# A change to a kernel

A Trainium2 kernel in raw Bass. Each change is traced through the code before it is run; then its result is given, and at the end why.

## The inputs

From the reference program:

~~~python
D_MODEL = 1024
BATCH = 1
SEQ = 256
DEPTH = 1
RET_WIDTH = D_MODEL
RET_HEADS = 8
RET_HEAD_DIM = RET_WIDTH // RET_HEADS
RET_CHUNK = 128
ROPE_BASE = 10000.0
LRU_WIDTH = D_MODEL
LRU_BLOCKS = 8
LRU_BLOCK_DIM = LRU_WIDTH // LRU_BLOCKS
LRU_C = 8.0
CONV_WIDTH = 4
MIX_WIDTH = RET_WIDTH + LRU_WIDTH
IN_SPLITS = (RET_WIDTH, 2 * RET_WIDTH, 3 * RET_WIDTH, 4 * RET_WIDTH, 4 * RET_WIDTH + LRU_WIDTH)
IN_WIDTH = 4 * RET_WIDTH + 2 * LRU_WIDTH
NORM_EPS = 1e-6
DEPTH_2 = 2
CTX_LEN = 256
GRID_W = 64
N_BRANCH = 3
BRANCH_W = D_MODEL // 2
HEAD_DIM = 64
ML_HEADS = 4
ML_HEAD_DIM = BRANCH_W // ML_HEADS
ML_CHUNK = 64
GQA_HEADS = BRANCH_W // HEAD_DIM
GQA_KV_HEADS = 2
GQA_GROUP = GQA_HEADS // GQA_KV_HEADS
NA_HEADS = BRANCH_W // HEAD_DIM
NA_WIN_R = 8
NA_WIN_C = 16
Q_BLOCK = 128
ROPE_THETA = 10000.0
FFN_DIM = ((8 * D_MODEL // 3 + 127) // 128) * 128
CONV_K = 3
EPS = 1e-6
IN_SPLITS_2 = tuple(sum(IN_SIZES[:i + 1]) for i in range(len(IN_SIZES) - 1))
def setup_inputs(seed=0):
    out = dict(first_inputs(seed))
    for name, value in second_inputs(seed + 1).items():
        if name != "x":
            out[name + "_2"] = value
    return out
def setup_inputs(seed=0):
    import zlib
    import numpy as np
    out = dict(_drawn_inputs(seed))
    spreads = {}
    factors = {'conv_b': 2.829,
     'gate_a_b': 34.225,
     'gate_x_b': 23.445,
     'g_post_ffn_2': 2.762,
     'g_ml_out_2': 3.097,
     'g_q_2': 8.0,
     'g_k_2': 8.0,
     'na_rpb_2': 25.557,
     'conv_b_2': 5.458}
    for name, (base, spread) in spreads.items():
        noise = np.random.default_rng([zlib.crc32(name.encode()), seed]).standard_normal(out[name].shape)
        drawn = base * np.exp(spread * noise) if base else spread * noise
        out[name] = jnp.asarray(drawn.astype(out[name].dtype))
    for name, factor in factors.items():
        out[name] = (out[name] * factor).astype(out[name].dtype)
    return out
~~~

## The kernel

This version passes the check below. Parts that the changes do not touch are left out, as marked.

~~~python
from contextlib import ExitStack
import numpy as np
import concourse.bass as bass
from concourse import mybir
F32 = mybir.dt.float32
F32R = mybir.dt.float32r
ACT = mybir.ActivationFunctionType
ALU = mybir.AluOpType
AX = mybir.AxisListType
P = 128
D = 1024
KD = D // P
T = 256
NT = T // P
TT = 2 * T
COLS = 512
KP = 2
RING = 4
RET_EVERY, RET_SKIP, GA_EVERY, ML_EVERY, GA_SKIP, GATE_EVERY = 4, 2, 1, 1, 6, 2
NA_EVERY, NA_SKIP = (2, 1.8), (18, 8)
MOD_BLOCKS = 6 * D // P
MOD_SLOTS, EARLY_MODS, EARLY_SLOTS = 2, 16, 4
BOTH_MODS = 2 * KD
EPS = 1e-6
HEADS = 8
MH = 4
AH = 8
HD = 64
BW = 512
FF = 2816
FB = FF // P
GRID = 64
WIN = 16
LAYERS = 2
NEG = -1e30
BIAS_SLOTS = 6
BIASES = 2 * AH
GATE_ROWS = 36
KV_COLS = 2 * P + 4 * MH
_VEC = [("norm_in_g", 8), ("conv_w", 32), ("conv_b", 8), ("gate_a_b", 8), ("gate_x_b", 8), ("lambda", 8)]
for _l in range(LAYERS):
    _VEC += [(f"b_mod{_l}", 48), (f"g_pre_mix{_l}", 8), (f"g_post_mix{_l}", 8), (f"g_pre_ffn{_l}", 8),
             (f"g_post_ffn{_l}", 8), (f"g_ml{_l}", 4), (f"ffn_w{_l}", 3 * 2 * FB), (f"ffn_b{_l}", 2 * FB),
             (f"i_bias{_l}", 1), (f"f_bias{_l}", 1)]
VAT, NV = {}, 0
for _n, _w in _VEC:
    VAT[_n] = NV
    NV += _w
_TAB = [("ident", 128), ("causal", 128), ("anticausal", 128), ("window", 64), ("rope_cos", 2 * HD),
        ("rope_sin", 2 * HD)]
TAT, NTAB = {}, 0
for _n, _w in _TAB:
    TAT[_n] = NTAB
    NTAB += _w
def ml_ranges(d, s, first):
    tiles = [t for t in range(first, 4) if ml_allowed(d, s, t)]
    out = []
    for t in tiles:
        if out and out[-1][1] == t * P:
            out[-1] = (out[-1][0], (t + 1) * P)
        else:
            out.append((t * P, (t + 1) * P))
    return out
def ml_allowed(d, s, t):
    if d == 0:
        return t >= s
    return s < 2 <= t or (s // 2 == t // 2 and s >= t)
def chunk(name, l, first, end, tiles=KD):
    return [(name, l, c, k) for c in range(first, end) for k in range(0, tiles, KP)]
def stream():
    out = chunk("w_in", 0, 0, 12)
    for first, end in ((KD, 2 * KD), (0, KD // 2), (KD // 2, KD)):
        for c in range(2):
            out += [("w_out", 0, c, k) for k in range(first, end, KP)]
    for l in range(LAYERS):
        out += chunk("w_in_2", l, 0, 9)
        out += chunk("w_in_2", l, 9, 11) + chunk("w_branch", l, 0, 2, BW // P)
        for b in (1, 2):
            for half in range(2):
                out += chunk("w_in_2", l, 9 + 2 * b + half, 10 + 2 * b + half)
                out += chunk("w_branch", l, 2 * b + half, 2 * b + half + 1, BW // P)
        out += chunk("w_out_2", l, 0, 2)
        out += chunk("w_up", l, 0, FB // 2)
        out += chunk("w_down", l, 0, 2, FB)
    return out
def piece(name, l, c):
    return stream().index((name, l, c, 0))
NPIECES = len(stream())
USED_COLS = [KV_COLS if name == "w_in_2" and c == 0 else COLS for name, _, c, _ in stream()]
FIRST_MERGE = stream().index(("w_in_2", 0, 9, 0))
WARM = 24
LAST_OUT = stream().index(("w_out", 0, 0, KD // 2))
FIRST_GA = stream().index(("w_in_2", 0, 3, 0))
FIRST_DOWN = stream().index(("w_down", 0, 0, 0))
FIRST_UP = stream().index(("w_up", 0, 0, 0))
def mod_after():
    at = [5, 6, 7, 9, 12, 15, 18, 21, 24, 27, 30, 34, 37, 40, 42, 44]
    at += [FIRST_GA + 7 + 3 * i // 4 for i in range(8)]
    at += [FIRST_MERGE + 4, FIRST_MERGE + 6]
    for first in (4, 12, 18, 24, 30):
        at += [FIRST_MERGE + first + 4 + 2 * i // 3 for i in range(6)]
    for c in range(FB // 2):
        at += [FIRST_UP + 4 * c + 5 + i for i in range(2 if c < 4 else 4)]
    at += [FIRST_DOWN + 4 + i for i in range(4)]
    return at
def mod_place(m):
    if m < EARLY_MODS:
        return m % EARLY_SLOTS, m // EARLY_SLOTS + 1, m - EARLY_SLOTS if m >= EARLY_SLOTS else None
    n = m - EARLY_MODS
    slot = n % MOD_SLOTS
    return slot, EARLY_MODS // EARLY_SLOTS + n // MOD_SLOTS + 1, m - MOD_SLOTS if n >= MOD_SLOTS else m - EARLY_SLOTS
def build(nc, wst, mods_in, c_in, x_in, ctx_in, vec_in, tab_in, rot_in, decay_in, gatew_in, rowg_in, gout_in, bias_in, out, plan,
          planning):
    es = ExitStack()
    base = (nc.sbuf_base + 31) // 32 * 32
    KB = 1024
    def sb(name, shape, at, dt=F32):
        return nc.alloc_sbuf_tensor_at(name, shape, dt, offset=base + int(at))
    resid = [sb("resid_c", [P, NT, D], 0), sb("resid_x", [P, NT, D], 8 * KB)]
    hT_hi = sb("hT_hi", [P, 2, KD, T], 16 * KB, F32R)
    hT_lo = sb("hT_lo", [P, 2, KD, T], 32 * KB, F32R)
    w_raw = sb("w_raw", [P, RING, KP * COLS], 48 * KB)
    w_hi = sb("w_hi", [P, RING, KP, COLS], 64 * KB, F32R)
    w_lo = sb("w_lo", [P, RING, KP, COLS], 80 * KB, F32R)
    R = 96 * KB
    C = R + 88.0625 * KB
    decay = sb("decay", [P, HEADS, T], 0)
    xT_hi = sb("xT_hi", [P, KD, T], 16 * KB, F32R)
    xT_lo = sb("xT_lo", [P, KD, T], 24 * KB, F32R)
    gatew = sb("gatew", [P, 2, HEADS, P], 32 * KB)
    xc = sb("xc", [P, HEADS, T], 40 * KB)
    mix_hi = sb("mix_hi", [P, 2 * KD, T], R, F32R)
    mix_lo = sb("mix_lo", [P, 2 * KD, T], R + 16 * KB, F32R)
    lru_r = sb("lru_r", [P, HEADS, T], R)
    lru_i = sb("lru_i", [P, HEADS, T], R + 16 * KB)
    qT = sb("qT", [P, HEADS, T], R + 32 * KB)
    kT = sb("kT", [P, HEADS, T], R + 40 * KB)
    v1 = sb("v1", [P, NT, D], R + 48 * KB)
    sg = sb("sg", [P, NT, D], R + 56 * KB)
    glT = sb("glT", [P, HEADS, T], R + 73 * KB)
    rot = sb("rot", [P, 2, T], R + 81 * KB)
    rot_tmp = sb("rot_tmp", [P, 2, T], R + 83 * KB)
    sT = sb("sT", [P, 2, 3 * P], R + 85 * KB)
    xn1 = sb("xn1", [P, NT, D], R + 32 * KB)
    mod_w3 = sb("mod_w3", [P, D], R + 68 * KB)
    gout_row = sb("gout_row", [P, D], R + 64 * KB)
    S = R
    ntmp_low = sb("ntmp_low", [P, 4, TT], S)
    o_mix = sb("o_mix", [P, 2 * NT, D], S)
    merged = sb("merged", [P, KD, TT], S)
    aq = sb("aq", [P, 2 * NT, BW], S)
    ak = sb("ak", [P, 2 * NT, P], S + 8 * KB)
    kdup = sb("kdup", [P, 2 * NT, 2 * P], S + 10 * KB)
    ml_w = sb("ml_w", [P, 2, 2 * NT, TT], S)
    mqT = sb("mqT", [P, MH, TT], R + 16 * KB)
    mkT = sb("mkT", [P, MH, TT], R + 24 * KB)
    mv = sb("mv", [P, 2 * NT, MH, P + 1], R + 32 * KB)
    zo = sb("zo", [P, 2 * NT, BW], R + 40.0625 * KB)
    gprob = sb("gprob", [P, 4, TT], R + 48.0625 * KB)
    ptmp = sb("ptmp", [P, 4, TT], R + 48.0625 * KB)
    gqT_hi = sb("gqT_hi", [P, 4, TT], R + 56.0625 * KB, F32R)
    y_ga = sb("y_ga", [P, 4, TT], R + 56.0625 * KB)
    gkT_hi = sb("gkT_hi", [P, 2, TT], R + 64.0625 * KB, F32R)
    gqT_lo = sb("gqT_lo", [P, 4, TT], R + 72.0625 * KB, F32R)
    gkT_lo = sb("gkT_lo", [P, 2, TT], R + 80.0625 * KB, F32R)
    av = sb("av", [P, 2 * NT, P], R + 68.0625 * KB)
    nqT_hi = sb("nqT_hi", [P, 4, TT], R + 64.0625 * KB, F32R)
    y_na = sb("y_na", [P, 4, TT], R + 64.0625 * KB)
    nkT_hi = sb("nkT_hi", [P, 4, TT], R + 72.0625 * KB, F32R)
    nkT_lo = sb("nkT_lo", [P, 4, TT], 0, F32R)
    nv = sb("nv", [P, 2 * NT, BW], R + 80.0625 * KB)
    junk_nv = sb("junk_nv", [P, D], R + 84.0625 * KB)
    mg_hi = sb("mg_hi", [P, 4, TT], R + 72.0625 * KB, F32R)
    mg_lo = sb("mg_lo", [P, 4, TT], R + 80.0625 * KB, F32R)
    yT_hi = sb("yT_hi", [P, 4, TT], R + 16 * KB, F32R)
    yT_lo = sb("yT_lo", [P, 4, TT], R + 24 * KB, F32R)
    nbias = sb("nbias", [P, BIAS_SLOTS, 4, GRID], R + 32 * KB)
    nprob = sb("nprob", [P, 4, TT], R + 40.0625 * KB)
    fT_hi = sb("fT_hi", [P, FB, TT], R, F32R)
    fT_lo = sb("fT_lo", [P, FB, TT], R + 44 * KB, F32R)
    o_ffn = [sb("o_ffn_c", [P, NT, D], 24 * KB), sb("o_ffn_x", [P, NT, D], 40 * KB)]
    at = [C]
# ... lines 183 to 200 left out
    att = small("att", [P, 4, 4])
# ... lines 202 to 213 left out
    bnst = sb("bnst", [P, 4, 8], rows_at + 128)
# ... lines 215 to 382 left out
    ret_var = Counter("ret_var")
# ... lines 384 to 396 left out
    signals = (acol_ready, blank_ready, gates_clear, gates_ready, ak_raw, ak_ready, aq_ready, bias_used, conv_done, conv_mid, conv_ready, exp_done,
# ... lines 398 to 401 left out
               qk_root, qk_ss, resid_ready, ret_hi, ret_root, ret_var, ret_y, root_ready, rows_ready, xT_hi_ready,
# ... lines 403 to 411 left out
    def take(pe, key, pool="rot"):
# ... lines 413 to 433 left out
        last = l == LAYERS - 1
# ... lines 435 to 451 left out
        def tell(self, counter, key):
            inc = counter.next(key)
            self.at = counter.name, counter.n
            return inc
# ... lines 456 to 459 left out
        def last(self):
            return by_name[self.at[0]], self.at[1]
        def mark(self, counter, key):
            plan[(counter.name, key)] = self.at
    A, W = Steps("act_chain"), Steps("dve_chain")
    with nc.Block() as block:
# ... lines 466 to 519 left out
        def _(pe):
# ... lines 521 to 605 left out
            def ret_out(h):
                pe.wait_ge(*drained_at(("rs", h)))
                ps = take(pe, ("ro", h), "ret")
# ... lines 609 to 612 left out
                mm.then_inc(*filled(("ro", h)))
# ... lines 614 to 958 left out
        def _(act):
# ... lines 960 to 970 left out
            def ahead(key):
                split_hi(plan.get(("filled", key), (0, 0, 0, 0))[3] + RING - 1)
# ... lines 973 to 1036 left out
            def ret_sqrt(h):
                ahead(("ro", h))
                act.wait_ge(*ret_var.at(h))
                a.activation(bnst[:, h % 2, 6:8], bnst[:, 2 + h % 2, 0:2], ACT.Sqrt).then_inc(*A.tell(ret_root, h))
# ... lines 1041 to 1176 left out
            for l in range(LAYERS):
# ... lines 1178 to 1205 left out
                def attention(kind, y, prob):
                    def exponential(h, t):
# ... lines 1208 to 1216 left out
                        a.activation(prob[:, prob_of(h, t), 0:keys(t)], psum((kind, "s", l, h, t))[:, 0:keys(t)], ACT.Exp,
                                     bias=att[:, h % 4, 0:1], accum_out=ss[:, 32 + t % 2 * AH + h:33 + t % 2 * AH + h])\
# ... lines 1219 to 1436 left out
        def _(dve):
            v = nc.vector
            lo_done = [0]
            def split_lo(upto):
                while lo_done[0] < min(upto, NPIECES):
                    p = lo_done[0]
                    dve.wait_ge(hi_ready, p + 1)
                    used = slice(0, USED_COLS[p])
                    v.tensor_tensor(w_lo[:, p % RING, :, used], w_raw[:, p % RING, :].rearrange("p (k n) -> p k n", k=KP)[:, :, used],
                                    w_hi[:, p % RING, :, used].bitcast(F32), ALU.subtract).then_inc(lo_ready, 1)
                    lo_done[0] += 1
            def ahead(key, more=0):
                split_lo(plan.get(("filled", key), (0, 0, 0, 0))[3] + RING - 1 + more)
            v.memset(onrm[:, 0, 0:P], 0.0).then_inc(*W.tell(blank_ready, 0))
            v.memset(zero[:], 0.0).then_inc(*W.next())
            v.memset(eps[:], EPS).then_inc(*W.tell(eps_ready, 0))
# ... lines 1453 to 1470 left out
                                           xT_hi[:, k, :].bitcast(F32), ALU.mult, ALU.subtract)\
                        .then_inc(*(W.drain(("xT", g)) if j else W.next()))
                W.mark(xT_ready, g)
            split_lo(RING)
            dve.wait_ge(*lam_ready.at(0))
            v.tensor_scalar(lam[:, 3, :], V("lambda", 0, HEADS), -1.0, 0.0, ALU.mult, ALU.max).then_inc(*W.next())
            dve.wait_ge(*W.last())
            v.tensor_tensor(lam[:, 2, :], lam[:, 2, :], lam[:, 3, :], ALU.add).then_inc(*W.next())
            dve.wait_ge(*W.last())
            v.tensor_scalar(lam[:, 0, :], lam[:, 2, :], -8.0, None, ALU.mult).then_inc(*W.next())
            v.tensor_scalar(lam[:, 1, :], lam[:, 2, :], -16.0, None, ALU.mult).then_inc(*W.tell(lam_scaled, 0))
            after = mod_after()
            def modulations():
                for m in range(LAYERS * MOD_BLOCKS):
                    l, j = divmod(m, MOD_BLOCKS)
                    sets = 2 if l == 0 or j < BOTH_MODS else 1
                    split_lo(after[m] - 1)
                    slot, count, _ = mod_place(m)
                    dve.wait_ge(mod_loaded[slot], 16 * count)
                    if m:
                        dve.wait_ge(mod_used, m)
                    for s in range(sets):
                        w = mod_slot[slot]
                        product = w if s == sets - 1 else junk_of_mod(m)
                        mm = v.scalar_tensor_tensor(product, w, 1.0, c_rows[:, s, :], ALU.mult, ALU.mult,
                                                    accum_out=modT[:, l, j, s:s + 1])
                        mm.then_inc(*(W.next() if s < sets - 1 else (mod_used, 1)))
                        yield
            mods = modulations()
            def mod_ops(n):
                for _ in range(n):
                    next(mods, None)
            def mod_bias(l, j0, j1, sets, done):
                dve.wait_ge(mod_used, done)
                b = V(f"b_mod{l}", j0, j1 - j0).unsqueeze(2).to_broadcast([P, j1 - j0, sets])
                v.tensor_tensor(modT[:, l, j0:j1, 0:sets], modT[:, l, j0:j1, 0:sets], b, ALU.add).then_inc(*W.next())
            def rotate(key, dst, b, rotated, tk):
                ahead(key)
                dve.wait_ge(*swapped.at(key))
                dve.wait_ge(rot_loaded, 16)
                ps = psum(key)[:].rearrange("p (b t) -> p b t", b=2)
                v.tensor_tensor(rot_tmp[:], ps, rot[:, 0, :].unsqueeze(1).to_broadcast([P, 2, T]), ALU.mult).then_inc(*W.drain(key))
                v.tensor_tensor(dst[:, b:b + 2, :], dst[:, b:b + 2, :], rot[:, 1, :].unsqueeze(1).to_broadcast([P, 2, T]), ALU.mult)\
                    .then_inc(*W.next())
                dve.wait_ge(*W.last())
                v.tensor_tensor(dst[:, b:b + 2, :], dst[:, b:b + 2, :], rot_tmp[:], ALU.add).then_inc(*W.tell(rotated, tk))
                dve.wait_ge(*W.last())
            def conv_pair(i):
                key = (("in", i // 2), i % 2)
                ahead(key)
                dve.wait_ge(*taps_begun.at(i))
                for j in range(3):
                    if j:
                        dve.wait_ge(*W.last())
                    late = 3 - j
                    for n in (2 * i, 2 * i + 1):
                        ps = psum(key)[:, n % 2 * T:n % 2 * T + T - late]
                        v.scalar_tensor_tensor(xc[:, n, late:T], ps, V("conv_w", 8 * j + n), xc[:, n, late:T], ALU.mult, ALU.add)\
                            .then_inc(*(W.drain(key) if j == 2 and n % 2 else W.next()))
                for n in (2 * i, 2 * i + 1):
                    W.mark(conv_ready, n)
            def ret_decay(h):
                key = ("rs", h)
                ahead(key)
                dve.wait_ge(*filled_at(key))
                ps = psum(key)
                if h >= 2:
                    ahead(("ro", h - 2))
                    dve.wait_ge(*filled_at(("ro", h - 2)))
                v.tensor_tensor(sT[:, h % 2, 0:T], ps[:, 0:T], decay[:, h, :], ALU.mult).then_inc(*W.next())
                v.tensor_tensor(sT[:, h % 2, T:T + P], ps[:, T:T + P], decay[:, h, 0:P], ALU.mult).then_inc(*W.drain(key))
            def ret_stats(h):
                key = ("ro", h)
                ahead(key)
                dve.wait_ge(*filled_at(key))
                ps = psum(key)
                for t in range(NT):
                    v.bn_stats(bnst[:, t, 0:6], ps[:, t * P:(t + 1) * P]).then_inc(*W.next())
                    dve.wait_ge(*W.last())
                    v.bn_aggr(att[:, 2 * (h % 2) + t, 0:2], bnst[:, t, 0:6]).then_inc(*W.next())
# ... lines 1551 to 1561 stand in the diff
                if h >= 2:
                    ahead(("ry", h - 2))
                    dve.wait_ge(*filled_at(("ry", h - 2)))
                for t in range(NT):
                    v.tensor_scalar(onrm[:, h % 2, t * P:(t + 1) * P], ps[:, t * P:(t + 1) * P], mu[:, t:t + 1],
                                    bnst[:, 2 + h % 2, 2 + t:3 + t], ALU.subtract, ALU.mult)\
                        .then_inc(*(W.drain(key) if t == NT - 1 else W.next()))
            def ret_gate(h):
                dve.wait_ge(*W.last())
                o = onrm[:, h % 2, :].rearrange("p (t c) -> p t c", t=NT)
                v.tensor_tensor(o, o, sg[:, :, h * P:(h + 1) * P], ALU.mult).then_inc(*W.tell(ret_y, h))
            def ret_lo(h):
                ahead(("ry", h))
                dve.wait_ge(*ret_hi.at(h))
                v.tensor_tensor(mix_lo[:, h, :], psum(("ry", h))[:, 0:T], mix_hi[:, h, :].bitcast(F32), ALU.subtract)\
                    .then_inc(*W.drain(("ry", h)))
            def rotated(c, dst, ready, i):
                for g in range(2):
                    rotate((("in", c), g), dst, 2 * (i + g), ready, i + g)
            def lru_input(n):
                ahead(("gate", n))
                dve.wait_ge(*drained_at(("gate", n)))
                v.tensor_tensor(lru_i[:, n, :], lru_i[:, n, :], xc[:, n, :], ALU.mult).then_inc(*W.tell(lru_ix, n))
            def lru_gating(n):
                ahead((("in", 6 + n // 4), n % 4 // 2))
                dve.wait_ge(*drained_at((("in", 6 + n // 4), n % 4 // 2)))
                v.tensor_tensor(xc[:, n, :], xc[:, n, :], glT[:, n, :], ALU.mult).then_inc(*W.tell(lru_gated, n))
            def lru_lo(n):
                dve.wait_ge(*lru_hi.at(n))
                v.tensor_tensor(mix_lo[:, HEADS + n, :], xc[:, n, :], mix_hi[:, HEADS + n, :].bitcast(F32), ALU.subtract)\
                    .then_inc(*W.tell(lru_y, n))
            def lru_scan(n):
                dve.wait_ge(*lru_a.at(n))
                v.tensor_tensor_scan(xc[:, n, :], lru_r[:, n, :], lru_i[:, n, :], 0.0, ALU.mult, ALU.add).then_inc(*W.next())
            split_lo(RING + 1)
            dve.wait_ge(*c_ready.at(0))
            mod_ops(2)
            split_lo(6)
            for i in range(2):
                conv_pair(i)
                split_lo(8 + i)
            mod_ops(2)
            split_lo(10)
            for i in range(2, 4):
                conv_pair(i)
                split_lo(10 + i)
            mod_ops(2)
            rotated(2, qT, q_ready, 0)
            split_lo(15)
            mod_ops(2)
            split_lo(16)
            for n in range(4):
                lru_input(n)
            mod_ops(2)
            rotated(3, kT, k_ready, 0)
            split_lo(20)
            for n in range(4, HEADS):
                lru_input(n)
            mod_ops(2)
            split_lo(23)
            mod_ops(2)
# ... lines 1623 to 1647 stand in the diff
            lru_scan(4)
            ret_decay(3)
            lru_scan(5)
            ret_norm(2)
            ret_gate(2)
            ret_lo(1)
            for n in (6, 7):
                lru_scan(n)
            dve.wait_ge(*W.last())
            split_lo(32)
            for n in range(4):
                lru_gating(n)
            ret_norm(3)
            ret_gate(3)
            ret_lo(2)
            for n in range(4):
                lru_lo(n)
            split_lo(35)
            ret_lo(3)
            split_lo(36)
            for n in range(4, HEADS):
                lru_gating(n)
            for n in range(4, HEADS):
                lru_lo(n)
            mod_ops(2)
            split_lo(37)
            mod_ops(2)
            split_lo(38)
            rotated(8, qT, q_ready, 2)
            split_lo(40)
            mod_ops(2)
            split_lo(41)
            mod_ops(2)
            rotated(9, kT, k_ready, 2)
            split_lo(44)
            mod_ops(2)
            ret_decay(4)
            mod_ops(2)
            ret_decay(5)
            ret_norm(4)
            ret_decay(6)
            ret_norm(5)
            for g in range(2):
                ahead((("in", 11), g))
                dve.wait_ge(*drained_at((("in", 11), g)))
            ret_gate(4)
            ret_gate(5)
            ret_decay(7)
            ret_norm(6)
            ret_gate(6)
            ret_lo(4)
            ret_norm(7)
            ret_gate(7)
# ... lines 1701 to 1707 stand in the diff
                pre = V(f"g_pre_{which}{l}", 0, KD)
                dve.wait_ge(*W.last())
                n = 2 if l == 0 or which == "mix" else 1
                v.tensor_scalar(scol[:, :, 0:n], modT[:, l, 8 * (o + 1):8 * (o + 2), 0:n], 1.0, None, ALU.add).then_inc(*W.next())
                dve.wait_ge(*W.last())
                v.tensor_tensor(scol[:, :, 0:n], scol[:, :, 0:n], pre.unsqueeze(2).to_broadcast([P, KD, n]), ALU.mult)\
                    .then_inc(*W.next())
            def post_gains(l, which):
                o = 0 if which == "mix" else 3
                dve.wait_ge(*W.last())
                g_post = V(f"g_post_{which}{l}", 0, KD)
                n = 2 if l == 0 else 1
                v.tensor_tensor(gcol[:, :, 0:n], modT[:, l, 8 * (o + 2):8 * (o + 3), 0:n],
                                g_post.unsqueeze(2).to_broadcast([P, KD, n]), ALU.mult).then_inc(*W.tell(gcol_ready, (l, which)))
            def norm_diag(l, which, t):
                dve.wait_ge(*root_ready.at((l, which, t)))
                v.reciprocal(ss[:, 4 + t:5 + t], rs[:, 56 + t:57 + t]).then_inc(*W.next())
                dve.wait_ge(*W.last())
                v.tensor_scalar(diag[:, t, :], ident, ss[:, 4 + t:5 + t], None, ALU.mult)\
                    .then_inc(*W.tell(diag_ready, (l, which, t)))
            def norm_tmp(l, which, gi, p):
                o = 0 if which == "mix" else 3
                key = ("nT", l, which, gi, p)
                of = groups(l, which)[gi]
                dve.wait_ge(*filled_at(key))
                s = 1 - of[0] // 2
                tmp = ntmp_pair(l, which, gi, p)
                for j in range(2):
                    k = 2 * p + j
                    v.tensor_scalar(tmp[:, j, :], psum(key)[:, j * len(of) * P:(j + 1) * len(of) * P], scol[:, k, s:s + 1],
                                    modT[:, l, 8 * o + k, s:s + 1], ALU.mult, ALU.add)\
                        .then_inc(*(W.drain(key) if j else W.next()))
                W.mark(hT_tmp_ready, (l, which, gi, p))
            def norm_lo(l, which, gi, p):
                dve.wait_ge(*hT_hi_ready.at((l, which, gi, p)))
                v.tensor_tensor(normed_pair(hT_lo, l, which, gi, p), ntmp_pair(l, which, gi, p),
                                normed_pair(hT_hi, l, which, gi, p).bitcast(F32), ALU.subtract)\
                    .then_inc(*W.tell(hT_ready, (l, which, gi, p)))
            def norm_second(l, which):
                for p in range(KD // 2):
                    norm_tmp(l, which, 1, p)
                    if p:
                        norm_lo(l, which, 1, p - 1)
                norm_lo(l, which, 1, KD // 2 - 1)
            v.memset(acol[:], 0.0).then_inc(*W.tell(gates_clear, 0))
            norm_gains(0, "mix")
            for t in range(NT):
                norm_diag(0, "mix", t)
            split_lo(LAST_OUT)
            for p in range(KD // 2):
                norm_tmp(0, "mix", 0, p)
                if p < 2:
                    split_lo(LAST_OUT + 1 + p)
                norm_lo(0, "mix", 0, p)
                if p >= 2:
                    split_lo(LAST_OUT + 1 + p)
            for t in range(NT):
                for c in range(2):
                    key = (("out", c), t)
                    ahead(key)
                    if t and c:
                        split_lo(LAST_OUT + 8)
                    dve.wait_ge(*filled_at(key))
                    r = resid[1][:, t, c * COLS:(c + 1) * COLS]
                    v.tensor_tensor(r, psum(key)[:], r, ALU.add).then_inc(*W.drain(key))
                W.mark(h1_ready, t)
                if t == 0:
                    dve.wait_ge(gout_loaded, 16)
                dve.wait_ge(*root_ready.at(("b1out", t)))
                v.reciprocal(rs[:, 2 + t:3 + t], rs[:, t:t + 1]).then_inc(*W.next())
                dve.wait_ge(*W.last())
                v.scalar_tensor_tensor(resid[1][:, t, :], resid[1][:, t, :], rs[:, 2 + t:3 + t], gout_row[:],
                                       ALU.mult, ALU.mult).then_inc(*W.tell(resid_ready, (0, "mix", 2 + t)))
                split_lo(LAST_OUT + 5)
                norm_diag(0, "mix", 2 + t)
            norm_second(0, "mix")
            def post(l, which, w, tts, gains, nxt):
                split_lo(piece("w_out_2" if which == "mix" else "w_down", l, 1) + RING - 1)
                dve.wait_ge(gain_loaded, 16 * gain_loads(l, which))
                if nxt is not None:
# ... lines 1788 to 1796 left out
                for g, t in enumerate(tts):
# ... lines 1798 to 1807 left out
                    v.tensor_tensor(ss[:, 24 + t:25 + t], ss[:, 8 + 2 * t:9 + 2 * t], ss[:, 9 + 2 * t:10 + 2 * t], ALU.add)\
# ... lines 1809 to 1820 left out
                    v.scalar_tensor_tensor(r, o, ss[:, 28 + t:29 + t], r, ALU.mult, ALU.add)\
# ... lines 1822 to 1836 left out
            for l in range(LAYERS):
# ... lines 1838 to 1848 left out
                for g, t in enumerate(q_tts):
# ... lines 1850 to 1854 left out
                    v.tensor_reduce(ss[:, 8 + 8 * t:16 + 8 * t], sq.rearrange("p (h d) -> p h d", h=AH), AX.X, ALU.add)\
# ... lines 1856 to 1861 left out
                v.tensor_reduce(ss[:, 40:48], sq.rearrange("p (h d) -> p h d", h=AH), AX.X, ALU.add).then_inc(*W.next())
                dve.wait_ge(*W.last())
                v.tensor_scalar(ss[:, 8:48], ss[:, 8:48], 1.0 / HD, EPS, ALU.mult, ALU.add).then_inc(*W.tell(qk_ss, l))
# ... lines 1865 to 1871 left out
                def heads(a_, n, ts, col, which, upto=0):
# ... lines 1873 to 1900 left out
                    v.tensor_tensor(a_[:, 2:4, :], a_[:, 2:4, :], gprob[:, 0:2, 0:n * HD], ALU.add).then_inc(*W.next())
# ... lines 1902 to 1904 left out
                if l == 0:
                    ones = [ident[:, o:o + 64].rearrange("p (d r) -> p d r", d=2)[:, :, 0:MH] for o in (0, 64)]
                    v.tensor_tensor(sel[:], ones[0], ones[1], ALU.add).then_inc(*W.next())
                def load_bias(i):
# ... lines 1909 to 1911 left out
                    v.tensor_tensor(b_, b_, tab[:, TAT["window"]:TAT["window"] + GRID].unsqueeze(1).to_broadcast([P, 4, GRID]),
                                    ALU.add).then_inc(*W.next())
                def attention(kind, prob):
# ... lines 1915 to 1918 left out
                    def maxes(h, t):
# ... lines 1920 to 1923 left out
                        if kind == "na" and t >= 2:
# ... lines 1925 to 1928 left out
                            v.tensor_tensor(sc, sc, nbias[:, i % BIAS_SLOTS, :, :], ALU.add).then_inc(*W.tell(bias_used, (l, i)))
                            dve.wait_ge(*W.last())
                        v.tensor_reduce(att[:, h % 4, 0:1], ps[:, 0:keys(t)], AX.X, ALU.max, negate=True)\
# ... lines 1932 to 1977 left out
                def gate_rows():
# ... lines 1979 to 1990 left out
                    v.tensor_tensor_scan(rows[fwd, 3, :], rows[fwd, 2, :], zeros(fwd, TT), 0.0, ALU.add, ALU.add)\
                        .then_inc(*W.next())
                    yield
                    v.tensor_tensor_scan(rows[bwd, 3, 0:T][:, ::-1], rows[bwd, 2, 0:T][:, ::-1], zeros(bwd, T), 0.0, ALU.add, ALU.add)\
# ... lines 1995 to 1997 left out
                    v.tensor_tensor_scan(rows[bwd, 3, T:TT][:, ::-1], rows[bwd, 2, T:TT][:, ::-1], zeros(bwd, T),
                                         rows[bwd, 3, 0:1], ALU.add, ALU.add).then_inc(*W.next())
# ... lines 2000 to 2025 left out
                for u, _ in enumerate(attention("ga", gprob)):
                    next(rows_steps, None)
                    if l == 0 and 10 <= u < 33 and u % 3:
                        mod_ops(1)
# ... lines 2030 to 2040 left out
                def ml_exponents(h, d, s):
# ... lines 2042 to 2056 left out
                    for n, (u0, u1, masked) in enumerate(ops):
                        fin = n == len(ops) - 1
                        src, dst = psum(key)[:, u0:u1], ml_w[:, d, s, u0:u1]
                        ins = (v.scalar_tensor_tensor(dst, src, ac, mask, ALU.add, ALU.min) if masked
                               else v.tensor_scalar(dst, src, ac, 0.0, ALU.add, ALU.min))
# ... lines 2062 to 2075 left out
                def ml_norm(h, d):
                    for g in range(len(q_tts) // 2):
# ... lines 2078 to 2093 left out
                        for j in range(2):
# ... lines 2095 to 2098 left out
                            else:
                                v.scalar_tensor_tensor(dst, ps[:, j, 0:P], rs[:, 50 + j:51 + j], dst, ALU.mult, ALU.add)\
# ... lines 2101 to 2126 left out
                for t in q_tts:
# ... lines 2128 to 2131 left out
                    v.tensor_reduce(ss[:, 8 + 4 * t:12 + 4 * t], mkT[:, 0, :].rearrange("p (h e) -> p h e", h=MH),
                                    AX.X, ALU.add).then_inc(*W.next())
                    dve.wait_ge(*W.last())
                v.tensor_scalar(ss[:, 8:24], ss[:, 8:24], 1.0 / P, EPS, ALU.mult, ALU.add).then_inc(*W.tell(ml_ss, l))
# ... lines 2136 to 2164 left out
                def merge(b, beside=None):
                    per = 512 // nq
                    banks = 4 // per
                    def gate_slots(half):
                        for n in range(KD // KP * banks):
                            if beside:
                                beside.slot()
                            if l == 0 and (n % 4 != 3 if b or half else n % 4 == 3):
                                mod_ops(1)
# ... lines 2174 to 2208 left out
                def branch(b, half, g, per):
# ... lines 2210 to 2217 left out
                    if b == 0:
                        v.scalar_tensor_tensor(m, m, 1.0, ps, ALU.add, ALU.mult).then_inc(*W.drain(key))
                    else:
                        v.scalar_tensor_tensor(gate, gate, 1.0, ps, ALU.add, ALU.mult).then_inc(*W.drain(key))
                        dve.wait_ge(*W.last())
                        v.tensor_tensor(m, m, gate, ALU.add).then_inc(*W.tell(gate_used, (l, b, half, g)))
# ... lines 2224 to 2232 left out
                for c in range(FB // 2 + lag):
                    for g in range(4 // per if c < FB // 2 else 0):
                        key = (("up", l, c), g)
                        ahead(key)
                        if not last:
                            mod_ops(1)
                        dve.wait_ge(*conv_mid.at((l, c, g)))
                        for tap in (0, 2):
                            if tap == 2:
                                dve.wait_ge(*W.last())
                            for j in range(per):
# ... lines 2244 to 2248 left out
                                v.scalar_tensor_tensor(dst, src, V(f"ffn_w{l}", tap * 2 * FB + blk), dst, ALU.mult, ALU.add)\
# ... lines 2250 to 2262 left out
                if not last:
                    mod_ops(4)
# ... lines 2265 to 2403 left out
~~~

## The check

Each version is built for the chip and then run in the instruction-level simulator with its race detector on. The run must end, and the outputs must be finite and agree with the reference within bounds. A version can fail by a data race, a semaphore race, a deadlock, NaN or inf, wrong values, a read of memory that it has not written, or a refusal by the build. The simulator fills memory that was never written with NaN and refuses most reads of bytes that still belong to an earlier tile. The race detector takes semaphore waits and drains, with what follows from them, as order. Queue order serves between TensorE's matmuls and transposes, except in the row-tile case below; on another engine it does not order a compute instruction's write after an earlier compute instruction's read, whatever the distance. It also counts as data races, when nothing orders them, two engines on one PSUM bank and 32-partition quadrant, reads included; two matmuls from different row tiles of one tiling mode into one bank and quadrant; and two Pool instructions in which different Q7 cores both read or both write the same 16 partitions, the cores being counted from each operand's start partition. A wait on an engine's compute instruction covers its earlier compute instructions. Most reads of SBUF or PSUM bytes last written under another tensor's name are refused, padding included.

## Change 1, to the kernel above

~~~diff
--- before.py
+++ after.py
@@ -1551,11 +1551,16 @@
                 dve.wait_ge(*W.last())
                 return key
             def ret_norm(h):
-                key = ret_stats(h)
+                ret_var_of(h)
+                ret_normed(h)
+            def ret_var_of(h):
+                ret_stats(h)
+                v.tensor_scalar(bnst[:, 2 + h % 2, 0:2], att[:, 2 * (h % 2):2 * (h % 2) + 2, 1], EPS, None, ALU.add)\
+                    .then_inc(*W.tell(ret_var, h))
+            def ret_normed(h):
+                key = ("ro", h)
                 ps = psum(key)
                 mu = att[:, 2 * (h % 2):2 * (h % 2) + 2, 0]
-                v.tensor_scalar(bnst[:, 2 + h % 2, 0:2], att[:, 2 * (h % 2):2 * (h % 2) + 2, 1], EPS, None, ALU.add)\
-                    .then_inc(*W.tell(ret_var, h))
                 dve.wait_ge(*ret_root.at(h))
                 v.reciprocal(bnst[:, 2 + h % 2, 2:4], bnst[:, h % 2, 6:8]).then_inc(*W.next())
                 dve.wait_ge(*W.last())
@@ -1623,25 +1628,20 @@
             dve.wait_ge(*lru_e2.at(HEADS - 1))
             v.tensor_scalar(xc[:], xc[:], 1.0, -1.0, ALU.min, ALU.mult).then_inc(*W.tell(lru_clamped, 0))
             split_lo(24)
-            mod_ops(2)
-            split_lo(25)
-            mod_ops(2)
-            split_lo(26)
             dve.wait_ge(decay_loaded, 16)
             ret_decay(0)
+            split_lo(26)
+            ret_decay(1)
+            ret_var_of(0)
             dve.wait_ge(*lru_mult.at(0))
             v.tensor_tensor(lru_i[:], lru_i[:], xc[:], ALU.mult).then_inc(*W.next())
-            dve.wait_ge(*W.last())
-            ret_decay(1)
-            ret_norm(0)
-            for n in range(3):
-                lru_scan(n)
+            ret_normed(0)
             for g in range(2):
-                ahead((("in", 5), g))
                 dve.wait_ge(*drained_at((("in", 5), g)))
             ret_gate(0)
             ret_decay(2)
-            lru_scan(3)
+            for n in range(4):
+                lru_scan(n)
             ret_norm(1)
             ret_gate(1)
             ret_lo(0)
@@ -1701,7 +1701,7 @@
             ret_lo(5)
             ret_lo(6)
             ret_lo(7)
-            mod_ops(2)
+            mod_ops(6)
             mod_bias(0, 0, 16, 2, 16)
             def norm_gains(l, which):
                 o = 0 if which == "mix" else 3
~~~

### Trace

1. The hunks.
 - Hunk 1 splits `ret_norm(h)` into `ret_var_of(h)` (stats, then the EPS add into `bnst[:, 2 + h % 2, 0:2]`, telling `ret_var`) and `ret_normed(h)` (wait on `ret_root`, reciprocal, normalisation of PSUM ("ro", h)).
 - Hunk 2 removes two `mod_ops(2)` and `split_lo(25)`, puts `ret_decay(0)` before `split_lo(26)`, moves `ret_decay(1)` and `ret_var_of(0)` ahead of the `lru_i` product, drops a `dve.wait_ge(*W.last())` and an `ahead((("in", 5), g))`, and gathers scans 0..3 after `ret_decay(2)`.
 - Hunk 3 turns the last `mod_ops(2)` into `mod_ops(6)`. It touches the modulation slots, `mod_used` and `modT`.

2. Hunk 1, operands. In `ret_var_of(0)`, `ret_stats` writes `att[:, 0:2, 0:2]` and ends with `dve.wait_ge(*W.last())`, so the EPS add reads settled variances. It writes `bnst[:, 2, 0:2]`; ScalarE reads these after `act.wait_ge(*ret_var.at(h))` and writes `bnst[:, 0, 6:8]`. The stats of a later head write only columns 0:6 of rows 0 and 1. For h=1 the rows are `att[:, 2:4]` and `bnst[:, 3]`. The regions are disjoint, and `dve.wait_ge(*ret_root.at(h))` orders the reciprocal.

3. Hunk 2, the removed wait. Does a scan read `lru_i` or overwrite `xc` before the big product finishes? The order is now: product, wait `ret_root` 0, reciprocal, `dve.wait_ge(*W.last())`, two normalisations, gate, decay 2, then scan 0. The wait names the reciprocal, an instruction after the product on the same engine, and a wait covers the earlier ones. Both the read-after-write on `lru_i` and the write-after-read on `xc` are ordered. The Trainium skill warns on its VectorE page that the engine's drain does not make a read-after-write safe, so this wait is what counts.

4. Hunk 2, the first product itself. `xc` was rewritten by ScalarE between `lru_clamped` and `lru_mult`; `dve.wait_ge(*lru_mult.at(0))` still stands in front. Moving `ret_var_of(0)` before it adds only a wait on filled ("ro", 0). That needs both of head 0's `sT` parts, produced by `ret_decay(0)` before it.

5. Hunk 2, weight splits. Without `split_lo(26)` can `ret_decay(0)` starve TensorE? It starts with `ahead(("rs", 0))`, which splits up to the piece count planned for that key plus 3. The dropped `ahead` for ("in", 5): `w_in` chunk 5 has pieces 20..23, and `split_lo(26)` has already done pieces 0..25. Closed.

6. `sT` reuse: `ret_decay(2)` writes `sT[:, 0]` after waiting on filled ("ro", 0). `onrm` slot 0 is written by head 0, then by head 2, after ("ry", 0) is filled. `ret_gate` opens with a wait on `W.last()`. Nothing changes there.

7. Modulation counting. The generator yields once per set, and layer 0 has 2 sets, so `mod_ops(2)` consumes exactly one block m. Before hunk 2 come seven calls: m=0 (after `split_lo(5)`), 1, 2, 3 (after 15), 4 (after 16), 5 (after 20), 6 (after 23). Old: m=7 after `split_lo(24)`, 8 after 25, 9 after 36, 10 after 37, 11 after 40, 12 after 41, 13 after 44, 14 after `ret_decay(4)`, 15 last.

8. New: m=7 after `split_lo(36)`, 8 after 37, 9 after 40, 10 after 41, 11 after 44, 12 after `ret_decay(4)`, and 13, 14, 15 in `mod_ops(6)`. The total is still 16, so `mod_bias(0, 0, 16, 2, 16)` finds `mod_used` at 16. No value is lost.

9. Does the later consumption block the loads? Early blocks have four slots: `mod_place` returns slot `m % EARLY_SLOTS` and predecessor `m - EARLY_SLOTS`. The load of m must follow the use of m-4, that is `mod_used` at least m-3. Loads are placed by `mod_after`: `at = [5, 6, 7, 9, 12, 15, 18, 21, 24, 27, 30, 34, 37, 40, 42, 44]`, indices into the weight stream. The loader (lines 466 to 519) is left out; the names and piece-granular positions indicate loads set between weight pieces of one issuing queue, but that is not printed.

10. Tabulate under that placement.
 - m=10 at piece 30 needs m=6, used after `split_lo(23)`: clear.
 - m=11 at piece 34 needs m=7. Old: used after `split_lo(24)`, ten pieces earlier. New: used only after `split_lo(35)`, `ret_lo(3)`, `split_lo(36)` and the gating.
 - m=12 at 37 needs m=8, after `split_lo(37)`: pieces 0..36, clear.
 - m=13 at 40 needs m=9, after `split_lo(40)`: clear.
 - m=14 at 42 needs m=10, after 41: clear.
 - m=15 at 44 needs m=11, after 44: clear.
 Only m=11 disagrees.

11. Follow m=11. The queue reaches it around piece 34 and waits for `mod_used` to reach 8. VectorE has counted 7 (m=0..6). To reach m=7 it runs `split_lo(36)`, whose last turn, p=35, does `dve.wait_ge(hi_ready, p + 1)`, i.e. 36. The hi split of piece 35 needs piece 35 in `w_raw`, and its load is behind the waiting m=11 load. VectorE waits on piece 35, piece 35 on the m=11 slot, the slot on VectorE: a cycle. It holds whether the block goes just before or just after piece 34.

12. Could something break the cycle? `mod_used` is incremented only in `modulations()`, on VectorE in program order, and no `mod_ops` stands between m=6 and that point: the printed lines there are scans, norms, gates, `split_lo(32)`, `split_lo(35)`. Lines 1551 to 1561 and 1623 to 1647 stand in the diff. If another queue carries the modulation loads, piece 35 passes freely and the cycle does not form; the printed lines do not settle this.

13. Junk and slot bytes: `mod_w3` at R+68 KB lies between `gout_row` (ends R+68) and `glT` (starts R+73), so later use meets no neighbour in the printed map. `junk_of_mod` and the other slots are left out.

14. Weighing. The retention reordering is closed, most delicately by the reciprocal's `W.last()` wait inside `ret_normed`. The remaining fault is the delay of m=7 beyond piece 35 while `mod_after` still places m=11 at 34. With loads interleaved in the weight queue it stops on every schedule. The forecast is a deadlock, with real doubt because the loader is unseen.

Verdict before the run: it deadlocks (chance of passing: 40 in 100).

### Result

The version deadlocked.

~~~text
DeadlockException: Deadlock detected!
simulate(): machine quiescent with 14 timeline(s) still parked — deadlock:
  Core 0: ACT waits for SP, SP waits for DVE, DVE waits for ACT.
  Core 0: ACT is stuck at I-12200 (EventSemaphore, just before kernel.py:968): raw_loaded3 (Sem119) is 128 and must be >= 144. SP I-247 (DMACopy, kernel.py:498) would add 16, but comes 1 instruction after I-245, where SP is stuck; 80 more instructions would add to it.
  Core 0: SP is stuck at I-245 (DMACopy, kernel.py:517): mod_used (Sem146) is 7 and must b
~~~

## Trying a fix

Step 11 found this cycle. `raw_loaded3` needs 144, nine loads of 16, so ACT lacks piece 35; SP is stuck before it at `mod_used` 7, whose target is cut but step 11 makes 8. A repair must use blocks 7 and 8 before piece 35, still behind head 0.

~~~diff
--- before.py
+++ after.py
@@ -1643,4 +1643,5 @@
             for n in range(4):
                 lru_scan(n)
+            mod_ops(4)
             ret_norm(1)
             ret_gate(1)
@@ -1702,5 +1703,5 @@
             ret_lo(6)
             ret_lo(7)
-            mod_ops(6)
+            mod_ops(2)
             mod_bias(0, 0, 16, 2, 16)
             def norm_gains(l, which):
~~~

Blocks 7 and 8 are now used before `ret_norm(1)`, where VectorE has asked only for much earlier pieces, so the load of block 11 can pass. From block 9 on the order equals that of the passing version, and the count still reaches 16 with the last call back at 2. The risk lies in the left-out `junk_of_mod`, whose area may be live there, or in a race that the deadlock hid. A pass is more likely than not. Chance of passing: 77 in 100.

The patched version passed the check.

The run confirms that the patch cures the deadlock; the patched version was not run on a chip. "A repair must use blocks 7 and 8" is false: step 10 needs only block 7 early, and block 8 is margin. Nor must the use stand "still behind head 0": the passing version used both blocks before `ret_decay(0)`. "Only for much earlier pieces" guesses at left-out plan values. The patch gives up the third hunk and puts both blocks before `ret_norm(1)`; `ret_decay(1)` still runs earlier. Moving the entry 34 in `mod_after` is another place.

## Why change 1 failed

The rule, from the code and the message, is that a load which waits on a consumer must not stand, in the same issuing queue, in front of data the consumer needs first. Before the change, the early use of block 7 kept that load from blocking the queue. A chip would likely hang too (not run): the Trainium skill's page on DMA puts a DMA's semaphore wait on the issuing sequencer.

The trace in hindsight. The verdict was right. Steps 9 to 11 decided it. Step 9 rested on the left-out loader; the result settles that one SP queue carries both kinds of load, and `split_lo(after[m] - 1)` already hinted at that order.

Step 13 is false in "later use meets no neighbour in the printed map": `mod_w3` covers R+68 to R+72 KB, which `av`, `nqT_hi` and `y_na` overlap. Those tensors belong to the later layer code, and the overlap plays no part here.

Step 5 closes the dropped `ahead` with pieces 0..25, while its split target uses a left-out plan value; the patched version drops it too. Step 4 says the move "adds only a wait on filled", but `ret_stats` also runs `ahead(key)`, which can wait for `hi_ready`, and waits on `W.last()`; this plays no part in the deadlock, since the patched version keeps the move.

To carry over. When work that frees a load slot is moved later in a kernel whose loads share one issuing queue, list for each later load the consumer count it waits for and the last weight piece that consumer needs first. Every such piece must be queued in front of that load.
